# A change to a kernel

A Trainium2 kernel in Tile. Each change is traced through the code before it is run; then its result is given, and at the end why.

## The inputs

From the reference program:

~~~python
D_MODEL = 1024
BATCH = 1
SEQ = 1024
DEPTH = 2
CHUNK = 64
Q_BLOCK = 128
N_MIXERS = 2
N_A_LAYERS = (DEPTH + 1) // 2
N_B_LAYERS = DEPTH // 2
FOX_HEADS = 16
FOX_HEAD_DIM = D_MODEL // FOX_HEADS
GLA_HEADS = 4
GLA_DK = D_MODEL // 2
GLA_DV = D_MODEL
GLA_HK = GLA_DK // GLA_HEADS
GLA_HV = GLA_DV // GLA_HEADS
GLA_RANK = 16
GLA_TAU = 16.0
FFN_HIDDEN = int(math.ceil(8 * D_MODEL / 3 / 256) * 256)
N_MOD = 6
EPS = 1e-6
kernel_name = "fox_gla_adaln_hybrid_trunk"
_drawn_inputs = setup_inputs
def setup_inputs(seed: int = 0) -> dict:
    key = jax.random.key(seed)
    ks = jax.random.split(key, 20)
    f32 = jnp.float32
    def nrm(k, shape, fan_in, mult=1.0):
        return jax.random.normal(k, shape, f32) * (mult * fan_in ** -0.5)
    D = D_MODEL
    fox_cols = 3 * D + FOX_HEADS
    gla_cols = 2 * GLA_DK + 2 * GLA_DV + GLA_RANK
    return {
        "x": jax.random.normal(ks[0], (BATCH, SEQ, D), f32),
        "c": jax.random.normal(ks[1], (BATCH, D), f32),
        "ada_w": nrm(ks[2], (DEPTH, D, N_MOD * D), D, 0.5),
        "ada_b": 0.01 * jax.random.normal(ks[3], (DEPTH, N_MOD * D), f32),
        "norm1_g": 1.0 + 0.02 * jax.random.normal(ks[4], (DEPTH, D), f32),
        "norm2_g": 1.0 + 0.02 * jax.random.normal(ks[5], (DEPTH, D), f32),
        "ffn_w_in": nrm(ks[6], (DEPTH, D, 2 * FFN_HIDDEN), D),
        "ffn_w_out": nrm(ks[7], (DEPTH, FFN_HIDDEN, D), FFN_HIDDEN),
        "fox_w_in": nrm(ks[8], (N_A_LAYERS, D, fox_cols), D),
        "fox_b_f": jax.random.uniform(ks[9], (N_A_LAYERS, FOX_HEADS), f32, 1.0, 4.0),
        "fox_w_out": nrm(ks[10], (N_A_LAYERS, D, D), D),
        "gla_w_in": nrm(ks[11], (N_B_LAYERS, D, gla_cols), D),
        "gla_w_a2": nrm(ks[12], (N_B_LAYERS, GLA_RANK, GLA_DK), GLA_RANK),
        "gla_b_a": 0.1 * jax.random.normal(ks[13], (N_B_LAYERS, GLA_DK), f32),
        "gla_g_o": 1.0 + 0.02 * jax.random.normal(ks[14], (N_B_LAYERS, GLA_DV), f32),
        "gla_w_out": nrm(ks[15], (N_B_LAYERS, GLA_DV, D), GLA_DV),
        "final_g": 1.0 + 0.02 * jax.random.normal(ks[16], (D,), f32),
    }
def setup_inputs(seed=0):
    import zlib
    import numpy as np
    out = dict(_drawn_inputs(seed))
    spreads = {}
    factors = {'ada_b': 3.433,
     'norm1_g': 6.463,
     'norm2_g': 6.647,
     'gla_b_a': 5.56,
     'gla_g_o': 8.0,
     'final_g': 2.865}
    for name, (base, spread) in spreads.items():
        noise = np.random.default_rng([zlib.crc32(name.encode()), seed]).standard_normal(out[name].shape)
        drawn = base * np.exp(spread * noise) if base else spread * noise
        out[name] = __import__('jax').numpy.asarray(drawn.astype(out[name].dtype))
    for name, factor in factors.items():
        out[name] = (out[name] * factor).astype(out[name].dtype)
    return out
~~~

## The kernel

This version passes the check below. Parts that the changes do not touch are left out, as marked.

~~~python
from collections import deque
from contextlib import ExitStack, contextmanager
import concourse.bass as bass
import concourse.tile as tile
from concourse import mybir
from concourse._compat import with_exitstack
from concourse.masks import make_identity
F32 = mybir.dt.float32
FR = mybir.dt.float32r
BF16 = mybir.dt.bfloat16
I32 = mybir.dt.int32
AF = mybir.ActivationFunctionType
ALU = mybir.AluOpType
P = 128
S = 1024
D = 1024
ND = D // P
HALF = 512
# ... lines 19 to 25 left out
class Ring:
# ... lines 27 to 30 left out
    def __call__(self, shape, dtype, name):
# ... lines 32 to 34 left out
        return self.pool.tile(shape, dtype, tag=s, name=f"{name}_{s}_{self.n}")
class Pair:
    def __init__(self, hi, lo):
        self.hi, self.lo = hi, lo
@with_exitstack
def trunk(ctx, tc, x, c, ada_w, ada_b, norm1_g, norm2_g, ffn_w_in, ffn_w_out,
# ... lines 41 to 46 left out
    big = ctx.enter_context(tc.tile_pool(name="big", bufs=1))
    psp = ctx.enter_context(tc.tile_pool(name="psp", bufs=1, space=bass.MemoryType.PSUM))
# ... lines 49 to 57 left out
    class Cycle:
        def __init__(self, v):
            self.v, self.i = v, -1
        def __call__(self, *_):
            self.i += 1
            return self.v[self.i % len(self.v)]
    class Views:
        def __init__(self, slots, n, shape, nm, dtype=F32):
            self.v = []
            for s in slots:
                t = big.tile([P, n] + shape, dtype, tag=s, name=f"{nm}_{s}")
                self.v += [t[:, i] for i in range(n)]
            self.i = 0
        def __call__(self, *_):
            r = self.v[self.i % len(self.v)]
            self.i += 1
            return r
    def hsl(hf):
        if hf < 2:
            return slice(hf * HALF, (hf + 1) * HALF)
        return slice(hf * 256, (hf + 1) * 256)
# ... lines 79 to 82 left out
    def run(g):
        for _ in g:
            pass
# ... lines 86 to 96 left out
    def weave(a, ta, b, tb, lags=None):
        ca = cb = 0.0
        a_on = b_on = True
        bb = nc.cur_bb.bb.instructions
        hist = {e: [] for e in lags or ()}
        while a_on or b_on:
            n = len(bb)
            if a_on and (not b_on or ca * tb <= cb * ta):
                r = next(a, None)
                a_on = r is not None
                ca += r or 0.0
                for e, h in hist.items():
                    new = [i for i in bb[n:] if i.engine == ENG[e]]
                    h.append(new[-1] if new else h[-1] if h else None)
            else:
                r = next(b, None)
                b_on = r is not None
                cb += r or 0.0
                for e, h in hist.items():
                    if len(h) > lags[e] and h[-1 - lags[e]] is not None:
                        for i in bb[n:]:
                            if i.engine == ENG[e]:
                                tc.add_manual_dep(i, h[-1 - lags[e]].name, mybir.DependencyInfo(
                                    mybir.DependencyClass.NoSync, mybir.DependencyReason.DATA), reason="order")
# ... lines 121 to 134 left out
    def split(hi, lo, src):
        nc.scalar.copy(hi, src)
        nc.vector.tensor_sub(lo, src, hi.bitcast(F32))
# ... lines 138 to 142 left out
    def enter_ffn():
        sl = list(ws.q)
        opr_["r"], opr_["sg"], opr_["keep"] = Ring(big, sl[:6]), sl[6:], False
        ex = Views(ex_sl, 2, [HALF], "ex").v
# ... lines 147 to 150 left out
        opr_["x"] = Views(list(wr.q), 2, [HALF], "xv").v
# ... lines 152 to 159 left out
    def load_w(src, name, ws=ws, later=False):
# ... lines 161 to 166 left out
        hi, lo, rw = flat(w.hi), flat(w.lo), flat(raw)
# ... lines 168 to 170 left out
        def parts(his=(0, 1), los=(0, 1, 2, 3)):
            for i in his:
                cs = slice(i * n // 2, (i + 1) * n // 2)
                with behind("A"):
                    nc.scalar.copy(hi[:, cs], rw[:, cs])
            for i in los:
                cs = slice(i * n // 4, (i + 1) * n // 4)
                with behind("G" if i < 3 else "D"):
                    (nc.gpsimd if i < 3 else nc.vector).tensor_sub(lo[:, cs], rw[:, cs], hi[:, cs].bitcast(F32))
# ... lines 180 to 209 left out
    def sum16(out, t, ps):
        nc.scalar.copy(t, ps[32:48, :])
        nc.vector.tensor_add(out, ps[0:16, :], t)
    class Weights:
        def __init__(self, loads):
            self.loads = deque(loads)
            self.got = deque()
            self.depth = 3
        def next(self):
            while self.loads and len(self.got) < self.depth:
                f, *a = self.loads.popleft()
                self.got.append(f(*a))
            return self.got.popleft()
    def mm3(ps, ah, al, bh, bl, start, stop):
        nc.tensor.matmul(ps, ah, bh, start=start, stop=False)
        nc.tensor.matmul(ps, ah, bl, start=False, stop=False)
        nc.tensor.matmul(ps, al, bh, start=False, stop=stop)
    def proj(ps, w, hs, hf):
        cs = hsl(hf)
        for k in range(8):
            mm3(ps, w.hi[:, k, :], w.lo[:, k, :], hs[k].hi[:, cs], hs[k].lo[:, cs], k == 0, k == 7)
            yield 0.65
    def proj_tok(ps, w2, hs, t):
        ts_ = psl(t)
        for k in range(8):
            w = w2[k // 4]
            mm3(ps, hs[k].hi[:, ts_], hs[k].lo[:, ts_], w.hi[:, k % 4, :], w.lo[:, k % 4, :], k == 0, k == 7)
# ... lines 237 to 241 left out
    take = lambda n: [fr.popleft() for _ in range(n)]
    xr = Ring(big, take(8))
    adr_sl = take(6)
    sqv = Views(take(1), 2, [D], "sq", BF16).v
# ... lines 246 to 250 left out
    yv = Views(mrows[2:], 2, [HALF], "y0")
    mrows = Views(mrows[:1], 8, [P], "mrows").v
    wst = Ring(big, take(5))
    acc2 = Views(take(1), 2, [2, 256], "acc2")
# ... lines 255 to 325 left out
    def last_of(e):
        return next(i for i in reversed(nc.cur_bb.bb.instructions) if i.engine == ENG[e])
# ... lines 328 to 332 left out
    def ada_end(l, j, acc):
        mp = pj([P, 2, 4], F32, f"mp{l}{j}")
# ... lines 335 to 359 left out
    def ada_steps(l, j, acc, raw_of, nt, ahead):
# ... lines 361 to 368 left out
        for _ in range(ahead):
# ... lines 370 to 390 left out
    class Pace:
# ... lines 392 to 394 left out
        def __call__(self, t):
            self.at += t
            while self.q and self.at >= 0:
                w = next(self.q[0], None)
# ... lines 399 to 407 left out
    ada0, ada0p, ada1 = Pace(), Pace(), Pace()
    def ada1_queue(js, acc, raws_):
        r = Cycle(raws_)
        for j in js:
            ada1.q.append(ada_steps(1, j, acc, r, 2, len(raws_) - 1))
# ... lines 413 to 478 left out
    def x_tr(hf, tp, i, vector):
        ps = (xt1r if hf else xt0r)([P, 2, 256], F32, f"xr{hf}{tp}{i}")
# ... lines 481 to 483 left out
        if (hf, i) not in xTs:
            xTs[(hf, i)] = big.tile([P, 2, HALF], F32, tag=(xb_sl if hf else xa_sl)[i], name=f"xT{hf}{i}")
        (nc.vector.tensor_copy if vector else nc.scalar.copy)(
            xTs[(hf, i)][:, :, 256 * tp:256 * tp + 256], ps)
    def x_spill(hf):
        for i in range(4):
            nc.sync.dma_start(xT_d[2 * i:2 * i + 2, :, hsl(hf)].rearrange("a p t -> p a t"), xTs[(hf, i)])
# ... lines 491 to 502 left out
    def rb_copy():
        t = big.tile([P, HALF], F32, tag=rb_sl, name="rbs")
        nc.scalar.copy(t, rbs[0])
        rbs.append(t)
    def h_mul(d):
        y = xps[d] = yv()
        nc.vector.tensor_mul(y, xTs[(1, d // 2)][:, d % 2], rbs[-1])
    def h_mod(d, hf, vector=True):
        hi = hT[d].hi[:, hsl(hf)]
        src = xps.pop(d)
        y = ys_[(d, hf)] = src if hf else yv()
        for o in (hi, y):
# ... lines 515 to 518 left out
    def h_lo(d, hf):
        hi, lo = hT[d].hi[:, hsl(hf)], hT[d].lo[:, hsl(hf)]
        nc.vector.tensor_sub(lo, ys_.pop((d, hf)), hi.bitcast(F32))
    def last_ins():
        return nc.cur_bb.bb.instructions[-1]
    def first_acc(hf):
        return [(w, bank(3 * hf + i, [P, HALF], f"{nm}s{hf}"))
                for i, (nm, w) in enumerate((("f", wf), ("q", wq0), ("k", wk0)))]
    def first_k(d, hf, acc, parts=(0, 1)):
        hi, lo = hT[d].hi[:, hsl(hf)], hT[d].lo[:, hsl(hf)]
        (_, f), (wq, q), (wk, k) = acc
        if 0 in parts:
            nc.tensor.matmul(f, wf[:, d, :], hi, start=d == 0, stop=False)
            for w, ps in ((wq, q), (wk, k)):
                nc.tensor.matmul(ps, w.hi[:, d, :], hi, start=d == 0, stop=False)
                nc.tensor.matmul(ps, w.lo[:, d, :], hi, start=False, stop=False)
        if 1 in parts:
            nc.tensor.matmul(f, wf[:, d, :], lo, start=False, stop=d == 7)
            for w, ps in ((wq, q), (wk, k)):
                nc.tensor.matmul(ps, w.hi[:, d, :], lo, start=False, stop=d == 7)
# ... lines 539 to 542 left out
    SPM, RBM = (3, 4)
# ... lines 544 to 559 left out
    def norm_half(xs, ss, hs, l, hf, psr, tmp, rest=None):
        rb = rms_rows(ss, f"{l}0{hf}", psr)
        gates = [(SPM, sp_ins[-1]), (RBM, last_ins())]
        cs = hsl(hf)
        def parts(k, y):
            hi, lo = hs[k].hi[:, cs], hs[k].lo[:, cs]
            if k % 2 == 0:
                nc.scalar.activation(hi, y, AF.Identity, bias=mcol(l, 0, k))
                nc.vector.scalar_tensor_tensor(lo, y, mcol(l, 0, k), hi.bitcast(F32),
                                               op0=ALU.add, op1=ALU.subtract)
            else:
                nc.scalar.activation(y, y, AF.Identity, scale=acol(l, 0, k), bias=mcol(l, 0, k))
                nc.scalar.copy(hi, y)
                nc.gpsimd.tensor_sub(lo, y, hi.bitcast(F32))
# ... lines 574 to 583 left out
        return gates
# ... lines 585 to 619 left out
    sr, tr, orr, pj = ps_rings(2, 3, 1, 2)
# ... lines 621 to 624 left out
    def qk_tiles(p):
# ... lines 626 to 633 left out
        return {nm: big.tile([P, S], FR, tag=sl, name=f"{nm}{p}") for nm, sl in at.items()}
    def q_evac(ps, t, hf):
        cs = hsl(hf)
# ... lines 637 to 643 left out
    def k_evac(ps, t, hf):
        cs = hsl(hf)
# ... lines 646 to 648 left out
        nc.scalar.copy(KA[0:64, cs], ps[0:64, :])
        nc.scalar.copy(KB[64:128, cs], ps[64:128, :])
        nc.scalar.copy(KA[64:128, cs], ps[0:64, :])
        nc.scalar.copy(KB[0:64, cs], ps[64:128, :])
        nc.vector.tensor_sub(KLA[0:64, cs], ps[0:64, :], KA[0:64, cs].bitcast(F32))
        nc.vector.tensor_sub(KLB[64:128, cs], ps[64:128, :], KB[64:128, cs].bitcast(F32))
    def w_loads(wmat, lo, w=P):
        return [(load_w, wmat[:, lo:lo + w], f"w{lo}_")]
    def v_loads(wmat, lo):
        return [(load_w, wmat[psl(k0, 4), lo:lo + 256], f"wv{lo}_{k0}") for k0 in (0, 4)]
    def out_loads(wmat, k0, kc):
        mw = 1024 // kc
        return [(load_w, wmat[psl(k0, kc), m0:m0 + mw], f"wo{k0}_{m0}") for m0 in range(0, D, mw)]
# ... lines 662 to 670 left out
    def depth(gr):
        return 4 if gr[0] < 2 else OD
    def op_raw(l, gr, abs_, ring=0):
        if not opr_:
            enter_ffn()
        n = depth(gr)
        if gr[0] < 0:
            w, cols, k0 = Wg, gr[1:], 0
        else:
            c0 = (gr[0] * FH if gr[0] < 2 else 0) + gr[1] * 2 * P
            cols = (c0, c0 + P)
            k0 = 0 if gr[0] < 2 else 2 * OD * (gr[0] - 2)
            w = (ffn_w_in if gr[0] < 2 else ffn_w_out)[l]
        for ab in abs_:
            r = raw_view(ring)[:, 0:n * P].rearrange("p (k m) -> p k m", k=n)
            c1 = cols[ab[0]]
            if gr[0] < 2:
# ... lines 688 to 691 left out
            raws.setdefault(gr, {})[ab] = r
    def op_block(l, gr, ab, *after):
        t = op_tile([depth(gr), P], f"o{l}{gr[0]}{gr[1]}{ab[0]}{ab[-1]}")
        split(t[:, 0], t[:, 1], raws[gr][ab])
# ... lines 696 to 698 left out
    def op_sums(l, gr, *after):
        r = raws[gr]
        a11, a21, a22 = r[A11], r[A21], r[A22]
        n = depth(gr)
# ... lines 703 to 707 left out
        t = op_tile([n, P], f"o{l}{gr[0]}{gr[1]}s")
# ... lines 709 to 712 left out
    def make_s4(gr):
        r = raws[gr]
        nc.gpsimd.tensor_sub(r[A12], r[A12], r[A11])
    def op_s2(l, gr):
        w = op_block(l, gr, A11)
        r = raws[gr]
        nc.gpsimd.tensor_sub(r["s"], r[A11], r[A12])
        return w
    def op_a12(l, gr):
        w = op_block(l, gr, A12)
        make_s4(gr)
        return w
    def op_out(l, k0, kc, m0, i):
# ... lines 726 to 729 left out
        nc.scalar.copy(t[:, 0], raw)
        (nc.gpsimd if i == 2 else nc.vector).tensor_sub(t[:, 1], raw, t[:, 0].bitcast(F32))
        return as_pair(t)
    def op_aw():
        raw = raw_view(0)[:, 0:P].rearrange("p (k m) -> p k m", k=8)
        nc.sync.dma_start(raw, Wg[:, 3072:3088].rearrange("(k p) m -> p k m", p=P))
# ... lines 736 to 739 left out
    def op_v(kind, k):
        def raw(kk, r):
            v = raw_view(0)
            nc.sync.dma_start(v, Wg[psl(kk), 1024 + r * HALF:1024 + (r + 1) * HALF])
# ... lines 744 to 761 left out
        nc.scalar.copy(t[:, 0], y)
# ... lines 763 to 765 left out
    def op_first(l, gr, ab, *loads):
        for a in loads:
            op_raw(l, *a)
        return op_block(l, gr, ab)
    A11, A12, A21, A22 = (0, 0), (0, 1), (1, 0), (1, 1)
    def ffn_loads(l):
        blk = lambda gr, ab, *after: (op_block, l, gr, ab, *after)
        sums = lambda gr, *after: (op_sums, l, gr, *after)
        outs = lambda k0, kc, n: [(op_out, l, k0, kc, m0, i) for i in range(n) for m0 in range(0, D, 512 // kc)]
        g, u = GROUPS[:2]
        four = (A11, A21, A22, A12)
        r = [(op_first, l, g, A11, (g, four), (u, (A11, A12))), blk(g, A12), blk(g, A21), blk(g, A22, (u, (A21, A22)))]
        gs = GROUPS[1:] + OGROUPS
        for a, n in zip(gs, gs[1:] + [None]):
            first, then = ((n, four[:2]),), ((n, four[2:]),)
            if n is None:
                first = then = ()
            if a == u:
                r += [blk(a, A11), blk(a, A12, *first), blk(a, A21), blk(a, A22, *then)]
                continue
            r += [blk(a, A11), sums(a, *first)]
            if a[0] < 2:
                r += [blk(a, A11), (op_a12, l, a), blk(a, A21, *then), blk(a, A22), blk(a, A12)]
            else:
# ... lines 790 to 796 stand in the diff
        r = [(op_aw,)] + [(op_v, kind, k) for kind in VKINDS for k in range(4)]
        for a, n in zip(MGROUPS, MGROUPS[1:] + [None]):
            first, then = ((n, four[:2]),), ((n, four[2:]),)
            if n is None:
                first = then = ()
            r += [(op_first, 1, a, A11, (a, four)) if a is MGROUPS[0] else blk(a, A11)]
            r += [(op_sums, 1, a, *first), blk(a, A11), (op_a12, 1, a), blk(a, A21, *then), blk(a, A22), blk(a, A12)]
        return r
    Wg = gla_w_in[0]
    loads = []
    for p in range(7):
        loads += w_loads(W, (p + 1) * P)
        if p < 6:
            loads += v_loads(W, 2 * D + (p // 2 + 1) * 256)
        loads += w_loads(W, D + (p + 1) * P)
    loads += out_loads(fox_w_out[0], 0, 4) + 2 * out_loads(fox_w_out[0], 4, 4)
# ... lines 813 to 819 stand in the diff
    zt = lpr([16, S], F32, "zt")
    ze = lpr([16, S], F32, "ze")
    cum = lpr([16, S], F32, "cum")
    qkt = {0: qk_tiles(0)}
    vts = {}
    wvs = {}
    def first_z(hf, acc):
        cs = hsl(hf)
        f = zt[:, cs]
        sum16(f, ze[:, cs], acc[0][1])
        nc.scalar.activation(ze[:, cs], f, AF.Abs, bias=bf)
        nc.vector.tensor_scalar(zt[:, cs], f, bf, 0.0, op0=ALU.add, op1=ALU.min)
        if hf:
            nc.scalar.activation(ze, ze, AF.Exp, scale=-1.0)
    def gates_end():
        nc.scalar.activation(ze, ze, AF.Ln, bias=1.0)
        nc.vector.tensor_sub(zt, zt, ze)
        nc.vector.tensor_tensor_scan(cum, zt, zt, 0.0, ALU.add, ALU.bypass)
        nc.sync.dma_start(cum_d, cum)
        load_cum(0)
        load_cum(1)
    def v_split(g, tp, ps):
# ... lines 842 to 879 left out
    wv0 = [load_w(W[psl(k0, 4), 2 * D:2 * D + 256], f"wv{k0}_", wvr, True) for k0 in (0, 4)]
    wvs[0] = [w for w, _ in wv0]
# ... lines 882 to 927 left out
    for n, (d, hf) in enumerate(rest0):
# ... lines 929 to 956 left out
    feed.depth = 1
# ... lines 958 to 961 left out
    def v_half(g, half, then=None):
        if g not in vts:
            vts[g] = []
        if g not in wvs:
            wvs[g] = [feed.next(), feed.next()]
        for tp in range(2 * half, 2 * half + 2):
            ps = pj([P, 2, 256], F32, f"vps{g}{tp}")
            for i in range(2):
                yield from proj_tok(ps[:, i, :], wvs[g], hT, 2 * tp + i)
# ... lines 971 to 975 left out
    def qk_proj(p, i):
        if i == 0:
            qkt[p] = qk_tiles(p)
        wt = feed.next()
        feed.depth = 3
        for hf in range(2):
            ps = pj([P, HALF], F32, f"qk{i}{p}{hf}")
            yield from proj(ps, wt, hT, hf)
# ... lines 984 to 987 left out
    def scores(u):
# ... lines 989 to 998 left out
        for qi in range(2):
# ... lines 1000 to 1002 left out
            for n_, (k0, k1) in enumerate(zip(cuts, cuts[1:])):
# ... lines 1004 to 1020 left out
    def outputs(u, lps):
# ... lines 1022 to 1061 left out
        nc.scalar.copy(ot, ops[64:128, :])
# ... lines 1063 to 1066 left out
    def finish(u, lps):
# ... lines 1068 to 1070 left out
        yield from outputs(u, lps)
        if (a, g) == (1, ORDER[-1]) and (p < 7 or "oT" in dbg):
            nc.sync.dma_start(oT_d[p], oTs[p])
    def attention(p):
        for a in range(2):
            for g in ORDER:
                u = (p, a, g)
                lps = yield from scores(u)
                if p:
                    ada0p(0.8)
                if pending[0] is not None:
                    yield from finish(*pending[0])
                pending[0] = (u, lps)
        if p == 7:
            yield from finish(*pending[0])
    def chain(*gs):
        for g in gs:
            yield from g
# ... lines 1089 to 1093 left out
    run(v_half(0, 0, gates_end))
    q_evac(accs[1][1][1], qkt[0], 1)
    k_evac(accs[1][2][1], qkt[0], 1)
    run(v_half(0, 1, lambda: split_after.update((e, last_of(e)) for e in "ADG")))
    in_order(begin)
    v_last = last_of("D")
    for p in range(7):
# ... lines 1101 to 1103 left out
        weave(attention(p), 23.0, chain(*parts), 31.0 if p < 6 else 20.8, LAGS)
# ... lines 1105 to 1118 left out
    def reload_h(src_d, hs, k, nm):
        raw = wr([P, S], F32, f"{nm}{k}")
        nc.sync.dma_start(raw, src_d[k])
        split(hs[k].hi, hs[k].lo, raw)
    def out_chunk(k0, kc, hs, xs, l, j, nm, halves, after=None, before=None, mt=2, behind=None):
        for m in range(8):
            if before is not None:
                yield from before(m)
            if m % mt == 0:
                wt = feed.next()
            ms = psl(m % mt)
            for hf in halves:
                cs = hsl(hf)
                ps = pj([P, width(hf)], F32, f"{nm}{k0}{m}{hf}p")
                for k in range(kc):
                    with ExitStack() as es:
# ... lines 1135 to 1137 left out
                        mm3(ps, wt.hi[:, k, ms], wt.lo[:, k, ms], hs[k0 + k].hi[:, cs], hs[k0 + k].lo[:, cs],
# ... lines 1139 to 1144 left out
    def last_chunk(k0, kc, hs, xs, l, j, nm, v, norm, mt=2, each=None, meanwhile=None, psr=None):
        behind = None
        for hf in (0, 2, 3) if each else (0, 1):
            sq = SumSq(v, hf, (0 if each else LATE1) if hf else 8)
            def after(m, h_, sq=sq):
                sq(m, xs[m][:, hsl(h_)])
# ... lines 1151 to 1156 left out
            run(out_chunk(k0, kc, hs, xs, l, j, f"{nm}{hf}", (hf,), after,
# ... lines 1158 to 1163 left out
    def fox_tail():
# ... lines 1165 to 1173 left out
        yield from out_chunk(0, 4, oh, xs, 0, 2, "fo", (0, 1), before=ahead)
    weave(attention(7), 27.0, fox_tail(), 36.0, LAGS)
    split(oh[7].hi, oh[7].lo, oTs[7])
# ... lines 1177 to 1181 left out
    def ffn_slots(sl):
        assert len(sl) == 19
        ex_sl[:] = sl[16:]
        return {"to": sl[0:4], "b": sl[4:12], "hid": sl[12:16]}
# ... lines 1186 to 1188 left out
    def ffn(l, oh, xs, slots, nm, mid, norm_end, each=None):
        nonlocal pj, pin
        pj, psr = ps_rings(6, 2)
        b = {}
        def block(name, sl):
            b[name] = [big.tile([P, 2, HALF], FR, tag=sl[k], name=f"{name}{l}{k}") for k in range(4)]
        hi = lambda t: t[:, 0]
        lo = lambda t: t[:, 1]
        sv = Views(slots["to"], 2, [HALF], f"ss{l}").v
        block("B11", slots["b"][0:4])
        block("B21", slots["b"][4:8])
        yav = Views(slots["hid"], 2, [HALF], f"ya{l}")
        ya = [yav() for _ in range(8)]
# ... lines 1202 to 1205 left out
        def normed(y, k, hf, rb):
            nc.vector.scalar_tensor_tensor(y, xs[k][:, hsl(hf)], acol(l, 1, k), rb, op0=ALU.mult, op1=ALU.mult)
        def split_t(t, y, shift=None):
            if shift is None:
                nc.scalar.copy(hi(t), y)
                nc.vector.tensor_sub(lo(t), y, hi(t).bitcast(F32))
            else:
                nc.scalar.activation(hi(t), y, AF.Identity, bias=shift)
                nc.vector.scalar_tensor_tensor(lo(t), y, shift, hi(t).bitcast(F32), op0=ALU.add, op1=ALU.subtract)
        def norm(hf, ss):
# ... lines 1216 to 1219 left out
            gates = [(SPM, sp_ins[-1]), (RBM, last_ins())]
# ... lines 1221 to 1223 left out
            return gates
# ... lines 1225 to 1233 left out
        yv_ = Views(slots["to"], 2, [HALF], f"yb{l}").v
# ... lines 1235 to 1252 left out
        def gate_view(i, key):
            if i % 2:
                return xs[key[0]][:, hsl(key[1])]
            if key[0] not in sgt:
                sgt[key[0]] = Views(sg[key[0]:key[0] + 1], 2, [HALF], f"sg{l}{key[0]}").v
# ... lines 1258 to 1261 left out
        for i in range(NPR):
            for nm_ in ("B11", "B12", "B21", "B22", "T1", "T2", "T3", "T4"):
# ... lines 1264 to 1266 left out
                hid_d[(nm_, i)] = tc.dram_tile([P, HALF] if raw_ else [P, 2, HALF], F32,
                                               name=f"hid{l}_{nm_}{i}")
# ... lines 1269 to 1316 left out
        def prod(w, t):
            ps = pin([P, HALF], F32, f"p{l}")
            n = len(t)
            for k in range(n):
                mm3(ps, w.hi[:, k, :], w.lo[:, k, :], hi(t[k]), lo(t[k]), k == 0, k == n - 1)
            tick()
            ada1(0.64 * n)
            return ps
        def add(G, key, ps, src=None):
# ... lines 1326 to 1329 left out
        pin = Ring(psp, list(pj.q) + list(psr.q))
        gs = [Group(*g) for g in GROUPS]
        second_half()
        wgs = [[[None, None], [None, None]] for _ in range(2)]
        def plain_tile(kind, m, hf, after=()):
            wg = wgs[kind]
            ps = pin([P, HALF], F32, f"p{l}")
            for k in range(8):
                if wg[m][k // 4] is None:
                    wg[m][k // 4] = feed.next()
                    feed.depth = 1
                w = wg[m][k // 4]
                t = (b["B12"] + B22)[k] if hf else (B11 + B21)[k]
                with ExitStack() as es:
# ... lines 1344 to 1346 left out
                    mm3(ps, w.hi[:, k % 4, :], w.lo[:, k % 4, :], hi(t), lo(t), k == 0, k == 7)
# ... lines 1348 to 1356 left out
        for kind, m, hf in ((0, 0, 1), (0, 1, 1), (1, 0, 1), (1, 1, 1), (1, 1, 0)):
# ... lines 1358 to 1370 left out
        pin, pj = Ring(psp, bk[:5]), Ring(psp, bk[5:])
        feed.depth = 5
# ... lines 1373 to 1376 left out
        early_raw = Cycle([xs[k][:, hsl(hf)] for k in (6, 7) for hf in range(2)])
        late_raw = Cycle(list(tmpv) + [opr_["u"][0]])
        o = [{} for _ in range(OC)]
        ONAMES = ("B11", "T1", "T2", "T3", "B21", "T4", "B22")
        FIRST = (3, 4, 5, 6, 0, 1, 2, 11, 12, 13, 14, 7, 8, 9, 10, 15, 16, 17, 18, 19, 20)
        def part(c_):
# ... lines 1383 to 1393 left out
            for j, n in enumerate(order):
# ... lines 1395 to 1406 left out
        def last_part():
            sl = slots["hid"] + slots["b"][4:8]
            for i in range(4):
                m = NFH - 4 + i
                h = hp[m] = Pair(big.tile([P, S], FR, tag=sl[2 * i], name=f"hh{l}{m}"),
                                 big.tile([P, S], FR, tag=sl[2 * i + 1], name=f"hl{l}{m}"))
                for hf in range(2):
                    cs, src = hsl(hf), hid_d[(BN[(m % 2, hf)], m // 2)]
                    nc.sync.dma_start(h.hi[:, cs].bitcast(F32), src[:, 0])
                    nc.sync.dma_start(h.lo[:, cs].bitcast(F32), src[:, 1])
                    yield
        def load_xr(i):
            for a in range(2):
                for hf in range(2):
                    xr[(a, hf)] = late_raw()
                    nc.sync.dma_start(xr[(a, hf)], x_sp[2 * i + a][:, hsl(hf)])
        nxt, n_nxt = [None], [0]
        def advance(n):
            while n_nxt[0] < n:
                next(nxt[0], None)
                n_nxt[0] += 1
        for X in gs[2:]:
            up = lambda n: advance(n) if X is gs[-1] else None
            if X is gs[-2]:
                ada1.flush()
                nxt[0] = part(0)
                advance(4)
            nc.scalar.copy(dest(X, C11), prod(feed.next(), B11))
            p5 = prod(feed.next(), T1)
            up(8)
            add(X, C12, prod(feed.next(), T2), C11)
            up(11)
            add(X, C11, prod(feed.next(), B21))
            fin(X, C11)
            add(X, C22, prod(feed.next(), T3), C12)
            add(X, C12, p5)
            up(15)
            add(X, C21, prod(feed.next(), T4), C22)
# ... lines 1445 to 1448 left out
            add(X, C12, prod(feed.next(), B22))
            fin(X, C12)
            up(21)
        bk = list(pin.q) + list(pj.q)
        pin, pj = Ring(psp, bk[:7]), Ring(psp, bk[7:])
        for i in range(4):
            zs[i] = big.tile([P, 2, HALF], F32, tag=slots["to"][i], name=f"z{l}{i}")
        for c_ in range(OC):
# ... lines 1457 to 1459 left out
            for i in range(4):
                Y1, Y3 = (xs[2 * i][:, hsl(hf)] for hf in range(2))
                Y2, Y4 = (xs[2 * i + 1][:, hsl(hf)] for hf in range(2))
                Z1, Z5 = zs[i][:, 0], zs[i][:, 1]
                if last and i == 3:
                    feed.depth = 3
                def p_(j):
                    ps = prod(feed.next(), o[c_][ONAMES[j]])
# ... lines 1468 to 1478 left out
                def onto(y, ps, first=True):
                    if c_ == 0 and first:
                        nc.scalar.copy(y, ps)
# ... lines 1482 to 1509 left out
        ada1.flush()
        bk = sorted(bk)
        n = 4 if each else 2
        pin, pj = Ring(psp, bk[3:3 + n]), Ring(psp, bk[:3] + bk[3 + n:])
        def meanwhile():
            for _ in range(2):
# ... lines 1516 to 1518 left out
        sv = Views(slots["b"][0:4], 2, [HALF], f"se{l}").v
        tmp = Views(slots["to"], 2, [HALF], f"te{l}")
# ... lines 1521 to 1523 left out
    slots = ffn_slots(rest)
    norm_banks = Ring(psp, ["b3", "b4"])
    B = {}
    ys1, ss1 = {}, []
    def blocks_half(hf, rb, tmp):
        cs = hsl(hf)
        for r, n0 in ((0, "B1"), (1, "B2")):
            nm = f"{n0}{hf + 1}"
            o = {"B11": 0, "B21": 4, "B12": 8, "B22": 12}[nm]
            B[nm] = [big.tile([P, 2, HALF], FR, tag=H_SL[o + k], name=f"m{nm}{k}") for k in range(4)]
# ... lines 1534 to 1540 left out
    def split_block(t, y, shift=None, pool=False):
        if shift is None:
            nc.scalar.copy(t[:, 0], y)
# ... lines 1544 to 1547 left out
    def split_half(hf):
        for k in range(8):
            t = B[f"B{1 + k // 4}{hf + 1}"][k % 4]
            split_block(t, ys1[(hf, k)], None if k % 2 else mcol(1, 0, k), pool=hf == 0)
    def norm_mixer(hf, ss, tmp):
# ... lines 1553 to 1556 left out
        gates = [(SPM, sp_ins[-1]), (RBM, last_ins())]
        blocks_half(0, rb, tmp)
        split_half(0)
        return gates
    def mid(*js):
        v = Views(slots["hid"], 2, [HALF], f"ad{js[0]}").v
# ... lines 1563 to 1568 left out
    gs_d = tc.dram_tile([8, P, S], F32, name="gs_d")
# ... lines 1570 to 1574 left out
    yb = Views(slots["b"][0:4], 2, [HALF], "yb1")
# ... lines 1576 to 1583 left out
    def block(nm, sl):
        B[nm] = [big.tile([P, 2, HALF], FR, tag=sl[k], name=f"m{nm}{k}") for k in range(4)]
# ... lines 1586 to 1590 left out
    for k in range(4):
        nc.gpsimd.tensor_sub(y11[k], y12[k], y11[k])
        split_block(B["T1"][k], y11[k])
        nc.vector.tensor_sub(y11[k], y22[k], y11[k])
        split_block(B["T2"][k], y11[k], even(k, mcol(1, 0, k + 4)))
    split_half(1)
    for k in range(4):
        nc.sync.dma_start(b12_d[k], B["B12"][k].bitcast(F32))
    aw = feed.next()
    feed.depth = 5
    aT = big.tile([P, S], FR, tag=sg[1], name="aT")
    nc.gpsimd.memset(aT.bitcast(F32), 0.0)
    def a_half(hf):
        ps = bk8([P, HALF], F32, f"aps{hf}")
        cs = hsl(hf)
        for k in range(8):
            t = B[f"B{1 + k // 4}{hf + 1}"][k % 4]
# ... lines 1608 to 1611 left out
        nc.scalar.copy(aT[0:16, cs], a)
        nc.vector.tensor_sub(aT[32:48, cs], a, aT[0:16, cs].bitcast(F32))
    xsl = list(x_slots)
    C = {}
    def c_block(nm, sl):
        v = Views(sl, 2, [HALF], f"vc{nm}").v
        C[nm] = v
    def v_prod(nm):
        t = B[nm]
        ps = [bk8([P, HALF], F32, f"vp{nm}{i}") for i in range(4)]
        for k in range(4):
            w = feed.next()
            for i in range(4):
                mm3(ps[i], t[k][:, 0, psl(i)], t[k][:, 1, psl(i)], w.hi, w.lo, k == 0, k == 3)
# ... lines 1626 to 1636 left out
    c_block("12", xsl[0:2])
    for t, ps in enumerate(v_prod("B11")):
        nc.scalar.copy(C["12"][t], ps)
    c_block("11", xsl[2:4])
    for t, ps in enumerate(v_prod("B21")):
# ... lines 1642 to 1644 left out
    for k in range(4):
        nc.vector.tensor_sub(y12[k], y22[k], y12[k])
        split_block(B["T3"][k], y12[k], even(k, ds[:, k:k + 1]))
    v_out("11", Ring(big, xsl[6:8]))
    for t, ps in enumerate(v_prod("T2")):
        nc.vector.tensor_add(C["12"][t], C["12"][t], ps)
    block("T4", slots["b"][0:4])
    for k in range(4):
        nc.vector.tensor_sub(y21[k], y21[k], y11[k])
        split_block(B["T4"][k], y21[k])
    c_block("22", xsl[4:6])
    for t, ps in enumerate(v_prod("T3")):
# ... lines 1657 to 1664 left out
    for t, ps in enumerate(v_prod("B22")):
        nc.vector.tensor_add(C["12"][t], C["12"][t], ps)
    c_block("21", xsl[6:8])
    stg = Ring(big, xsl[2:4])
    for t, ps in enumerate(v_prod("T4")):
        nc.vector.tensor_add(C["21"][t], C["22"][t], ps)
    v_out("21", stg)
    for t, ps in enumerate(v_prod("T1")):
# ... lines 1673 to 1676 left out
    ada_v = Views(slots["to"][0:2], 2, [HALF], "ad").v
# ... lines 1678 to 1683 left out
    pin, pj = Ring(psp, bk[:5]), Ring(psp, bk[5:])
    gr_ = Ring(big, slots["to"][2:4] + xsl[0:2])
    def gates(h):
        b16, t2 = gr_([P, S], F32, f"b16_{h}"), gr_([P, S], F32, f"t2_{h}")
        for hf in range(2):
            cs = hsl(hf)
            ps = pj([P, HALF], F32, f"z{h}{hf}")
            nc.tensor.matmul(ps, w2t[:, 0, psl(h)], aT[:, cs], start=True, stop=False)
            nc.tensor.matmul(ps, w2t[:, 1, psl(h)], aT[:, cs], start=False, stop=True)
            nc.scalar.activation(t2[:, cs], ps, AF.Abs, bias=bacol(h))
            nc.vector.tensor_scalar(b16[:, cs], ps, bacol(h), 0.0, op0=ALU.add, op1=ALU.min)
        yield
        nc.scalar.activation(t2, t2, AF.Exp, scale=-1.0)
        nc.scalar.activation(t2, t2, AF.Ln, bias=1.0)
        nc.vector.tensor_sub(t2, b16, t2)
        for hf in range(2):
            cs = hsl(hf)
            nc.vector.tensor_tensor_scan(b16[:, cs], rm, t2[:, cs], 0.0, ALU.mult, ALU.add)
        b3 = b16.rearrange("p (n c) -> p n c", c=P)
        cols = sm.tile([P, 3, NB], F32, tag="dec", name=f"dec{h}")
        mid_, nmid, last = (cols[:, i] for i in range(3))
        nc.vector.tensor_scalar(mid_, b3[:, :, CH - 1], 1.0 / 16, None, op0=ALU.mult)
        nc.vector.tensor_scalar(nmid, b3[:, :, CH - 1], -1.0 / 16, None, op0=ALU.mult)
        nc.vector.tensor_scalar(last, b3[:, :, P - 1], 1.0 / 16, None, op0=ALU.mult)
        nc.scalar.activation(decs[:, h], last, AF.Exp)
        yield
        ek, eq = gr_([P, S], F32, f"ek{h}"), gr_([P, S], F32, f"eq{h}")
        for i, (t, sc, bias) in enumerate(((ek, -1.0 / 16, mid_), (t2, -1.0 / 16, last), (eq, 1.0 / 16, nmid))):
            for n in range(NB):
                nc.scalar.activation(t[:, psl(n)], b16[:, psl(n)], AF.Exp, scale=sc, bias=bias[:, n:n + 1])
                if n == 3:
                    yield
            nc.scalar.dma_start(fac_d[h, i], t)
        nc.scalar.activation(b16, b16, AF.Exp, scale=1.0 / 16)
        nc.scalar.dma_start(fac_d[h, 3], b16)
        yield
    pool_m = (slots["b"][4:8] + slots["hid"] + xsl[2:4] + xsl[6:8] + ex_sl + xsl[4:6] + slots["b"][0:4] + slots["to"][2:4] + xsl[0:2]
              + sg + slots["to"][0:2])
    assert len(pool_m) == 29
    mq = deque(pool_m)
# ... lines 1724 to 1730 stand in the diff
            w = feed.next()
            for k in range(4):
                mm3(ps, w.hi[:, k, :], w.lo[:, k, :], t[k][:, 0], t[k][:, 1], k == 0, k == 3)
            ada1(2.56)
            return ps
        add = lambda o, ps, src=None: nc.vector.tensor_add(d[o], d[o if src is None else src], ps)
        nc.scalar.copy(d[0], prod(B["B11"]))
        p5 = prod(B["T1"])
        yield
        add(1, prod(B["T2"]), 0)
        yield
        add(0, prod(B["B21"]))
        fin(0)
        yield
        add(3, prod(B["T3"]), 1)
        add(1, p5)
        yield
        add(2, prod(B["T4"]), 3)
        fin(2)
        add(3, p5)
        fin(3)
        yield
# ... lines 1753 to 1765 stand in the diff
    yv = Views(mtake(1), 2, [HALF], "gy")
    vr = Ring(big, mtake(4))
    kdr_ = Ring(big, mtake(2))
    gsv = Views(mtake(2), 2, [HALF], "gs")
    s_slot, on_slot, atz_slot, ahl_slot = mtake(4)
    ad_sl = mtake(2)
    assert not mq
    atz = Views([atz_slot], 2, [4, P], "atz")
    athl = Ring(big, [ahl_slot])
    fr_ = {}
    def front(h, i, hf, src, loaded=None):
        fs = loaded or load_fac(h, i, hf)
        if i == 0:
            y, kd = yv(), kdraw()
            nc.vector.tensor_mul(y, src, fs[0])
            nc.vector.tensor_mul(kd, src, fs[1])
            t = opnd([P, 2, HALF], FR, f"kin{h}{hf}")
            split(t[:, 0], t[:, 1], y)
            fr_[("kd", h, hf)], fr_[("k", h, hf)] = kd, t
            return
        for nm, f in zip(("qb", "qs"), fs):
            y = yv()
            nc.vector.scalar_tensor_tensor(y, src, QS, f, op0=ALU.mult, op1=ALU.mult)
            t = opnd([P, 2, HALF], FR, f"{nm}{h}{hf}")
            split(t[:, 0], t[:, 1], y)
            fr_[(nm, h, hf)] = t
    def load_fac(h, i, hf):
        fs = [facv(), facv()]
# ... lines 1794 to 1800 stand in the diff
        nc.sync.dma_start(B["B12"][k].bitcast(F32), b12_d[k])
    bk = list(pin.q) + list(pj.q)
    bk.sort()
    pj, atr, kvr, opr, trr = (Ring(psp, x) for x in (bk[:3], bk[3:4], bk[4:5], bk[5:7], bk[7:8]))
    for v_ in atz.v:
        nc.gpsimd.memset(v_, 0.0)
    S_t = big.tile([P, 2, 2, 256], FR, tag=s_slot, name="S_t")
    on_t = big.tile([P, 2, 2, 256], F32, tag=on_slot, name="on_t")
    ada_v = Views(ad_sl, 2, [HALF], "ad2").v
    ada1_queue((3, 4), ada_v[0][:, 0:256], ada_v[1:4])
    ADA_A, ADA_B = 2.2, 1.0
    def front_gen(h):
        wt = [None, None]
        for hf in range(2):
            for i in range(2):
                fs = load_fac(h, i, hf)
                if wt[i] is None:
                    wt[i] = feed.next()
                ps = pj([P, HALF], F32, f"gf{h}{i}{hf}")
                for k in range(8):
                    t = B[f"B{1 + k // 4}{hf + 1}"][k % 4]
                    mm3(ps, wt[i].hi[:, k, :], wt[i].lo[:, k, :], t[:, 0], t[:, 1], k == 0, k == 7)
                    yield 0.65
# ... lines 1824 to 1829 stand in the diff
            t = vr([P, 2, 2, 256], FR, f"gvt{h}{tp}")
            nc.sync.dma_start(t.bitcast(F32), v_d[h, tp])
            r.append(t)
        return r
    def load_gs(h):
        r = {}
        for g in range(2):
            for dv in range(2):
                r[(dv, g)] = gsv()
                nc.sync.dma_start(r[(dv, g)], gs_d[2 * h + dv][:, hsl(g)])
                nc.scalar.activation(r[(dv, g)], r[(dv, g)], AF.Silu)
        return r
    def head_back(h, vt, gs):
        dec = decs[:, h]
        kd = {}
        S_, I_ = slice(0, 2), lambda t, i: (t[:, 0, psl(i)], t[:, 1, psl(i)])
        def kd_trans(g):
            tp = trr([P, 4, P], F32, f"kdt{h}{g}")
            for i in range(4):
                nc.tensor.transpose(tp[:, i, :], fr_[("kd", h, g)][:, psl(i)], ident)
            kd[g] = kdr_([P, 2, 4, P], FR, f"kd{h}{g}")
            split(kd[g][:, 0], kd[g][:, 1], tp)
        def intra(g):
            ap = atr([P, 4, P], F32, f"at{h}{g}")
            for i in range(4):
                mm3(ap[:, i, :], *I_(fr_[("k", h, g)], i), *I_(fr_[("qb", h, g)], i), True, True)
# ... lines 1856 to 1861 left out
        def state(n):
            kv = kvr([P, 256], F32, f"kv{h}{n}")
            v = vt[n // 2]
            mm3(kv, kd[n // 4][:, 0, n % 4, :], kd[n // 4][:, 1, n % 4, :], v[:, 0, n % 2, :], v[:, 1, n % 2, :],
# ... lines 1866 to 1875 left out
        def og_out(g):
            for dv in range(2):
# ... lines 1878 to 1883 left out
                if h < 3 or "og" in dbg:
                    nc.sync.dma_start(og_d[2 * h + dv][:, hsl(g)], d)
# ... lines 1886 to 1889 left out
        for g in range(2):
# ... lines 1891 to 1896 left out
            for half in range(2):
                o = opr([P, 2, 256], F32, f"go{h}{g}{half}")
                sst = sm.tile([P, 2], F32, tag="gss", name=f"gss{h}{g}{half}")
                for i2 in range(2):
                    i = 2 * half + i2
                    pr = 4 * g + i
                    v = vt[pr // 2]
                    oo = o[:, i2, :]
                    mm3(oo, ahl[:, 0, i], ahl[:, 1, i], v[:, 0, pr % 2, :], v[:, 1, pr % 2, :], True, pr == 0)
                    yield 0.35
                    if pr:
                        mm3(oo, *I_(fr_[("qs", h, g)], i), sp[pr][:, 0], sp[pr][:, 1], False, True)
                        yield 0.35
                    if pr + 2 < NB:
                        sp[pr + 2] = state(pr + 1)
                        yield 0.35
                    junk = sm.tile([P, 256], BF16, tag="junk", name=f"junk{h}{pr}")
                    nc.scalar.activation(junk, oo, AF.Square, accum_out=sst[:, i2:i2 + 1])
                nc.vector.tensor_scalar(sst, sst, 1.0 / 256, EPS, op0=ALU.mult, op1=ALU.add)
                nc.gpsimd.tensor_tensor(sst, sst, mhalf[:, 0:2], op=ALU.pow)
                for i2 in range(2):
                    nc.vector.tensor_scalar(on_t[:, half, i2], o[:, i2, :], sst[:, i2:i2 + 1], None, op0=ALU.mult)
                yield 0.01
# ... lines 1920 to 1929 stand in the diff
        for k in range(4):
            reload_h(og_d, oh, k, "gr")
            for k_ in (2 * k, 2 * k + 1):
                nc.sync.dma_start(xs[k_], x_d[k_])
        for k in (4, 5):
            reload_h(og_d, oh, k, "gr")
# ... lines 1936 to 1941 stand in the diff
            cs = hsl(g)
            split(oh[6 + dv].hi[:, cs], oh[6 + dv].lo[:, cs], gs3[(dv, g)])
    ada1.flush()
    dump_d("og", og_d)
    rest = [s_ for s_ in pool_m if s_ not in x_slots and s_ not in sg]
    late_sl = [s_ for s_ in rest if s_ in list(vr.q) + list(kdr_.q) + [s_slot, on_slot, atz_slot, ahl_slot]
               + pool_m[0:9] + pool_m[21:23]]
    rest = [s_ for s_ in rest if s_ not in late_sl] + late_sl
    slots = ffn_slots(rest)
    fin_sl = Ring(big, H_SL[0:8])
    fz = {}
    def final_scale(m, hf):
        z = fzv()[:, 0:width(hf)]
        nc.scalar.mul(z, xs[m][:, hsl(hf)], fgcol(m))
        fz[(m, hf)] = z
    def final_norm(hf, ss, tmp):
        n = width(hf) // P
        rs = rms_cols(ss, f"f{hf}", pin, n)
        ring = Ring(psp, list(pin.q) + list(pj.q)) if hf == 3 else pin
        for i in range(n):
            t = hsl(hf).start // P + i
            ob = fin_sl([P, D], F32, f"ob{t}")
            for q in range(2):
# ... lines 1965 to 1967 left out
                cs = hsl(q)
# ... lines 1969 to 1974 left out
    def fzv():
        if not fzs:
            fzs.append(Views(H_SL[8:16], 2, [HALF], "fz"))
# ... lines 1978 to 1985 left out
def kernel(**inputs):
# ... lines 1987 to 1989 left out
    from concourse import mybir as _mybir
    from concourse.bass_utils import run_bass_kernel_spmd as _run
# ... lines 1992 to 1997 left out
    for i, (shape, dtype) in enumerate(_OUTS):
# ... lines 1999 to 2005 left out
~~~

## The check

Each version is built for the chip and then run in the instruction-level simulator with its race detector on. The run must end, and the outputs must be finite and agree with the reference within bounds. A version can fail by a data race, a semaphore race, a deadlock, NaN or inf, wrong values, a read of memory that it has not written, or a refusal by the build. The simulator fills memory that was never written with NaN and refuses most reads of bytes that still belong to an earlier tile. Tile gives a tile its slot at its first write; tiles of one tag take their slots in the order in which the code first writes them, while other ready work may be reordered; a deadlock over slots is found when the kernel is built. The race detector takes semaphore waits and drains, with what follows from them, as order. Queue order serves between TensorE's matmuls and transposes, except in the row-tile case below; on another engine it does not order a compute instruction's write after an earlier compute instruction's read, whatever the distance. It also counts as data races, when nothing orders them, two engines on one PSUM bank and 32-partition quadrant, reads included; two matmuls from different row tiles of one tiling mode into one bank and quadrant; and two Pool instructions in which different Q7 cores both read or both write the same 16 partitions, the cores being counted from each operand's start partition. A wait on an engine's compute instruction covers its earlier compute instructions. Most reads of SBUF or PSUM bytes last written under another tensor's name are refused, padding included.

## Change 1, to the kernel above

~~~diff
--- before.py
+++ after.py
@@ -790,7 +790,7 @@
                 r += [(op_s2, l, a), blk(a, A21, *then), blk(a, A12), blk(a, A22), blk(a, "s")]
         return r + outs(NFH - 4, 4, 2 + l)
     VKINDS = ("A11", "A12", "S2", "S3", "S4", "A22", "S1")
-    MGROUPS = [(-1, 2048 + 2 * h * P, 2048 + (2 * h + 1) * P) for h in range(4)] + [(-1, 512, 0)]
+    MGROUPS = [(-1, 2048 + 2 * h * P, 2048 + (2 * h + 1) * P) for h in range(2)] + [(-1, 512, 0)]
     def mixer_loads():
         blk = lambda gr, ab, *after: (op_block, 1, gr, ab, *after)
         four = (A11, A21, A22, A12)
@@ -813,7 +813,8 @@
     loads += ffn_loads(0)
     loads += mixer_loads()
     for h in range(1, 4):
-        loads += w_loads(Wg, 512 + h * P) + w_loads(Wg, h * P)
+        loads += w_loads(Wg, 512 + h * P) + w_loads(Wg, h * P) + w_loads(Wg, 2560 + (h - 1) * P)
+    loads += w_loads(Wg, 2560 + 3 * P)
     loads += out_loads(gla_w_out[0], 0, 4) + 2 * out_loads(gla_w_out[0], 4, 4)
     loads += ffn_loads(1)
     feed = Weights(loads)
@@ -1724,7 +1725,7 @@
     mtake = lambda n: [mq.popleft() for _ in range(n)]
     opnd = Ring(big, mtake(9))
     order_m = {}
-    dsts = [Views(sl, 2, [HALF], f"gd{n}").v for n, sl in enumerate((xsl[6:8], xsl[4:6], xsl[2:4], xsl[6:8], xsl[4:6]))]
+    dsts = [Views(sl, 2, [HALF], f"gd{n}").v for n, sl in enumerate((xsl[6:8], xsl[2:4], xsl[4:6]))]
     def products(X, d, fin):
         def prod(t):
             ps = pin([P, HALF], F32, "gp")
@@ -1753,13 +1754,19 @@
         add(1, prod(B["B22"]), 1)
         fin(1)
         yield
-    for h in range(4):
-        g = gates(h)
+    def all_gates():
+        for h in range(4):
+            yield from gates(h)
+    g = all_gates()
+    for h in range(2):
         def r_fin(o, d=dsts[h], h=h):
             nc.sync.dma_start(gs_d[2 * h + o // 2][:, hsl(o % 2)], d[o])
         for _ in products(MGROUPS[h], dsts[h], r_fin):
             next(g, None)
-        run(g)
+            next(g, None)
+            next(g, None)
+            next(g, None)
+    run(g)
     ada1.flush()
     facv = Views(mtake(4), 2, [HALF], "fac")
     kdraw = Views(mtake(1), 2, [HALF], "kdr")
@@ -1794,7 +1801,7 @@
         for n, f in enumerate(fs):
             nc.sync.dma_start(f, fac_d[h, 2 * i + n][:, hsl(hf)])
         return fs
-    for _ in products(MGROUPS[4], dsts[4], lambda o: front(0, o // 2, o % 2, dsts[4][o])):
+    for _ in products(MGROUPS[2], dsts[2], lambda o: front(0, o // 2, o % 2, dsts[2][o])):
         pass
     block("B12", H_SL[8:12])
     for k in range(4):
@@ -1824,6 +1831,22 @@
                 ada1(5.1)
                 front(h, i, hf, ps, fs)
                 yield 0.01
+    def r_gen(j):
+        w = feed.next()
+        for hf in range(2):
+            ps = pj([P, HALF], F32, f"gr{j}{hf}")
+            for k in range(8):
+                t = B[f"B{1 + k // 4}{hf + 1}"][k % 4]
+                mm3(ps, w.hi[:, k, :], w.lo[:, k, :], t[:, 0], t[:, 1], k == 0, k == 7)
+                yield 0.65
+            ada1(5.1)
+            y = yv()
+            nc.scalar.copy(y, ps)
+            nc.sync.dma_start(gs_d[j][:, hsl(hf)], y)
+            yield 0.01
+    def chain(*gens):
+        for g in gens:
+            yield from g
     def load_v(h):
         r = []
         for tp in range(4):
@@ -1920,10 +1943,9 @@
             yield from og_out(g)
     feed.depth = 3
     for h in range(3):
-        weave(head_back(h, load_v(h), load_gs(h)), 13.0, front_gen(h + 1), 20.8)
+        weave(head_back(h, load_v(h), load_gs(h)), 13.0, chain(front_gen(h + 1), r_gen(4 + h)), 31.2)
     ws.q.extend(sg)
     oh = new_h("gh")
-    gs3 = load_gs(3)
     x_slots = [s_ for s_ in pool_m[9:15]] + [s_ for s_ in pool_m[6:8]]
     xs = [big.tile([P, S], F32, tag=x_slots[k], name=f"x1_{k}") for k in range(8)]
     def go_tail():
@@ -1936,6 +1958,8 @@
         for w in out_chunk(0, 4, oh, xs, 1, 2, "go", (0, 1)):
             ada1(w)
             yield w
+    run(r_gen(7))
+    gs3 = load_gs(3)
     weave(head_back(3, load_v(3), gs3), 13.0, go_tail(), 36.0)
     for dv in range(2):
         for g in range(2):
~~~

### Trace

1. The hunks, in order.
 - `MGROUPS` shrinks from five groups to three: R columns for heads 0 and 1, then `(-1, 512, 0)`.
 - `loads` gains four plain R weights, at 2560, 2688, 2816 and 2944.
 - `dsts` drops to three Views: `xsl[6:8]`, `xsl[2:4]`, `xsl[4:6]`.
 - The gates of all heads are chained and advanced four times per product yield.
 - The last `products` call uses index 2.
 - `r_gen(j)` is new: PSUM from `pj`, staging in `yv`, DRAM rows `gs_d[j]`. `chain` is defined again.
 - The head loop weaves `chain(front_gen(h + 1), r_gen(4 + h))`, with cost 31.2.
 - `run(r_gen(7))` is added after `ws.q.extend(sg)`, `oh`, `xs` and `def go_tail`, and `gs3 = load_gs(3)` moves behind it.

2. Do feed order and columns agree? `gs_d` row 2h+o//2 holds columns 2048+128·row, so row 4 is column 2560 and row 7 is 2944. The list after `mixer_loads` is k1,q1,r4, k2,q2,r5, k3,q3,r6, r7, out0 and on. `front_gen(h)` pops k then q, `r_gen(4+h)` pops its r, and `r_gen(7)` pops r7 before any `out_chunk`. `mixer_loads` and `products` both run over three groups of seven products. The orders agree.

3. Do the gates finish? `gates` yields once, once, three times inside the factor loop and once at the end, which is 6 per head and 24 in all. `products` yields 6 times per group; two groups with four `next` calls give 48. Extra `next(g, None)` calls are harmless and `run(g)` closes any rest. The heads keep their order on `gr_` and `dec`, so those rings see the same sequence of tiles.

4. Do the `dsts` slots clash? `gd1` in `xsl[2:4]` is last read by the `gs_d` DMA before `products(MGROUPS[2], ...)` starts. The operand in pool slot 8 (`xsl[2]`) and `facv` (slots 9 to 12) are written afterwards in the code. `gd2` stays in `xsl[4:6]`, as the old fifth entry did. No reversed order appears.

5. Are `gs_d` rows written before their reads? `load_gs(2)` needs rows 4 and 5, made in trips h=0 and h=1. `load_gs(3)` needs row 6 from trip 2 and row 7 from `run(r_gen(7))`, which stands directly before it. Tile follows these DRAM tiles, so the loads wait for the stores.

6. Are the operands of `r_gen` legal? The matmul is 128 by 512 fp32 into one bank; ScalarE copies PSUM to SBUF in fp32; the DMA reads SBUF. The Trainium skill's PSUM page allows a ScalarE read of PSUM and bars DMA there, and no DMA touches PSUM here. `yv` is pool slot 14 and `xs[5]` has the same tag, but the first write of `xs[5]` is in `go_tail`, after `r_gen(7)` in the code. `oh` is also created earlier than the last reads of `B`; its printed writes (`reload_h`) come later. `new_h` is left out.

7. Which slots does the weight ring now reach? `pool_m` runs b[4:8] 0-3, hid 4-7, xsl[2:4] 8-9, xsl[6:8] 10-11, `ex_sl` 12-14, xsl[4:6] 15-16, b[0:4] 17-20, to[2:4] 21-22, xsl[0:2] 23-24, `sg` 25-26, to[0:2] 27-28. The takes are 9, 4, 1, 1, 4, 2, 2, then four: `s_slot` 23, `on_slot` 24, `atz_slot` 25, `ahl_slot` 26. So `sg` holds `atz` and the `athl` ring. `ws.q.extend(sg)` puts those two tags at the end of a ring that had six, by `sl[:6], sl[6:]` in `enter_ffn`. A weight is a hi and a lo tile; with both taken from `ws`, the six slots hold three weights and the fourth load after the extension lands on tags 25 and 26. The body of `Ring` and the tile lines of `load_w` are left out.

8. When was that fourth load before the change? With depth 3, each `next` loads one and leaves two. After `front_gen(3)`, out0 and out1 were ready. `go_tail` takes a weight at m=0,2,4,6, loading out2, out3, out4, out5. The load on tags 25 and 26 was out5, at m=6, three quarters through `go_tail`.

9. When is it now? After r6 is popped, r7 and out0 remain. `run(r_gen(7))` comes after the extension and its `feed.next()` loads out1. Then m=0 loads out2, m=2 loads out3, and m=4 loads out4 on tags 25 and 26. That is halfway through `go_tail`.

10. Has `head_back(3)` made its last tile on tag 26 by then? The weave keeps fractions of 13.0 and 36.0 equal, so the midpoint is near 6.5 of `head_back`. Printed yields of g=0: pr 0 to 3 give 4+3+4 steps of 0.35 plus 0.02, which is 3.87. Printed yields of g=1: 4+4+2 steps plus 0.02, which is 3.52. The rest, about 5.6 of 13, is in left-out lines and `og_out`, one call per g. An even split gives g=0 an end near 6.7. `state(4)` at pr=3 also needs `kd[1]`, so work for g=1 must already lie before that point and moves the end later. If `ahl` for g=1 is made in the g=1 trip, it is written in the code after out4's lo on tag 26. Its allocation line is left out.

11. What follows from that order? out4 hi on tag 25 waits for the release of `atz`, which needs the g=1 masking writes and their consumers. out4 lo on tag 26 needs out4 hi. The g=1 `athl` tile comes after out4 lo on tag 26, so it waits until out4 lo is released. out4 is read in the chunk over oh[4..7], and oh[6], oh[7] come from `gs3`, the output of head 3, which needs the g=1 `athl`. This is a closed slot cycle, whatever the engine order, and it is found at the build. Before the change, out5 at 75 percent fell behind the g=1 `athl`.

12. Weighing: numbers, DRAM order and staging close. The extra load after `ws.q.extend(sg)` moves a weight onto live head-3 slots one step earlier, and the printed costs place it ahead of the g=1 tile. The left-out allocation line keeps some doubt. The forecast is a slot deadlock, with a pass the main alternative.

Verdict before the run: it deadlocks (chance of passing: 37 in 100).

### Result

The version passed the check.

## Why change 1 passed

A near version deadlocked:

~~~text
DeadlockException: Deadlock detected!
Tile x1_2_16043 (needed by I-16157, InstDMACopy from kernel.py::1955) is waiting for a slot of tag 's52' of pool 'big' (bufs=1); all of that tag's slots are held by fac_s52_14299.
Tile x1_1_16042 (needed by I-16152, InstDMACopy from kernel.py::1955) is waiting for a slot of tag 's37' of pool 'big' (bufs=1); all of that tag's slots are held by fac_s37_14298.
Tile x1_3_16044 (needed by I-16158, InstDMACopy from kernel.py::1955) is waiting for a slot of tag 's53' of pool 'big' (bufs=1); all of that tag's slots are held by fac_s53_14300.
[cut]
~~~

From that version to this one:

~~~diff
--- before.py
+++ after.py
@@ -1726,5 +1726,5 @@
     opnd = Ring(big, mtake(9))
     order_m = {}
-    dsts = [Views(sl, 2, [HALF], f"gd{n}").v for n, sl in enumerate((xsl[6:8], xsl[4:6], xsl[2:4], xsl[6:8], xsl[4:6]))]
+    dsts = [Views(sl, 2, [HALF], f"gd{n}").v for n, sl in enumerate((xsl[6:8], xsl[2:4], xsl[4:6]))]
     def products(X, d, fin):
         def prod(t):
~~~

The riskiest line is the shortened `dsts`. With three entries in `MGROUPS`, the last `products` call uses `dsts[2]`, and its `fin` calls `front`, which calls `load_fac` while products are still being formed. `facv` takes pool slots 9 to 12, and slot 9 is the second slot of `xsl[2:4]`.

The near version kept the old tuple, so its `dsts[2]` lay on `xsl[2:4]`. There `fin(0)` writes the fac tile on slot 9 before `add(3, prod(B["T3"]), 1)` first writes the destination tile on that tag. By the stated slot rule the destination waits for the fac tile, which later heads still use. Those heads' fronts write the shared `yv` tile behind head 0's Q fronts, which read head 0's Q halves, `d[2]` and `d[3]`, and these lie in that waiting destination tile. That closes a cycle.

The message shows the far end: `x1_1`, `x1_2`, `x1_3` wait for fac tiles never released. `x_slots` begins with `pool_m[9:15]`, so these are slots 10 to 12. The blocked destination is likely in the cut part.

Here `gd2` is on `xsl[4:6]`, slots 15 and 16, next used by `vr` after the products. `gd1`, on `xsl[2:4]`, is written and stored before any fac tile. The passing kernel was protected likewise: its fifth entry was `xsl[4:6]`, and its third served only R.

On a chip. No chip run of this version is shown, and a pass in the simulator leaves that open.

The trace in hindsight. Step 10 went wrong and steps 11 and 12 rest on it. It put the out4 load "near 6.5 of `head_back`" and the end of g=0 near 6.7 by an even split of unseen cost. The gap is 0.17, less than one 0.35 yield, so no order follows.

It also took 36.0 as the true total of `go_tail`. `out_chunk` makes 8·2·4 = 64 `mm3` calls; at the 0.65 that `proj` and `front_gen` yield for the same width (its own yield is not printed), that is 41.6, which moves out4 to 20.8·13/36, about 7.5. Step 10 itself saw that `state(4)` reads `kd[1]` during g=0, which shows some g=1 work made early. The cycle of step 11 was therefore conditional; the pass shows it did not close.

The shift of one load in step 9 recounts correctly. Step 4 held the real point, that `gd2` is on `xsl[4:6]` and slots 9 to 12 are `facv`, but did not ask what another choice would break.

To carry over. When a list of slots is shortened and its last entry is used by a callback that writes other tiles, check that entry's tags against every tile the callback first writes midway. A slot cycle that depends on an interleaving estimated within one yield is not established.
